# A change to a kernel

A Trainium2 kernel in raw Bass. Each change is traced through the code before it is run; then its result is given, and at the end why.

## The inputs

From the reference program:

~~~python
D_MODEL = 2048
BATCH = 1
SEQ = 512
DEPTH = 1
N_MIXERS = 3
D_INNER = D_MODEL
DIFF_HEADS = 8
DIFF_QK_DIM = D_INNER // (2 * DIFF_HEADS)
DIFF_V_DIM = 2 * DIFF_QK_DIM
MOBA_HEADS = 16
MOBA_HEAD_DIM = D_INNER // MOBA_HEADS
MOBA_BLOCK = 256
MOBA_TOPK = 3
MOBA_Q_CHUNK = 32
FOX_HEADS = 16
FOX_HEAD_DIM = D_INNER // FOX_HEADS
FORGET_W_SCALE = 0.1
FORGET_B_MIN = 2.0
FORGET_B_MAX = 5.0
REL_BUCKETS = 32
REL_MAX_DIST = 128
REL_HEADS = 16
Q_BLOCK = 128
LN_EPS = 1e-5
RMS_EPS = 1e-5
NEG = -1e30
DN_ALPHA = (2.0 * DEPTH) ** 0.25
DN_BETA = (8.0 * DEPTH) ** -0.25
kernel_name = "hybrid_diff_moba_fox_deepnorm"
~~~

The reference program's inputs, by name, type and shape:

~~~text
x: float32 [1, 512, 2048]
rel_bias: float32 [32, 16]
w_in_0: float32 [2048, 8192]
lam_q1_0: float32 [128]
lam_k1_0: float32 [128]
lam_q2_0: float32 [128]
lam_k2_0: float32 [128]
subln_g_0: float32 [256]
w_out_0: float32 [2048, 2048]
ln_g_0: float32 [2048]
ln_b_0: float32 [2048]
w_in_1: float32 [2048, 8192]
w_out_1: float32 [2048, 2048]
ln_g_1: float32 [2048]
ln_b_1: float32 [2048]
w_in_2: float32 [2048, 8208]
b_f_2: float32 [16]
w_out_2: float32 [2048, 2048]
ln_g_2: float32 [2048]
ln_b_2: float32 [2048]
w_in_3: float32 [2048, 8192]
lam_q1_3: float32 [128]
lam_k1_3: float32 [128]
lam_q2_3: float32 [128]
lam_k2_3: float32 [128]
subln_g_3: float32 [256]
w_out_3: float32 [2048, 2048]
ln_g_3: float32 [2048]
ln_b_3: float32 [2048]
~~~

## The kernel

This version passes the check below. Parts that the changes do not touch are left out, as marked.

~~~python
from contextlib import ExitStack
import math
import concourse.bass as bass
import numpy as np
from concourse import mybir
ALU = mybir.AluOpType
ACT = mybir.ActivationFunctionType
F32 = mybir.dt.float32
F32R = mybir.dt.float32r
P = 128
SEQ = 512
D = 2048
PAIRS = 8
PW = D // PAIRS
HD = PW // 2
ST = SEQ // P
XK = 2
KT = D // P
X_UNITS = [slice(0, 1), slice(1, 2), *(slice(k, k + XK) for k in range(2, KT, XK))]
QK = 4
QUARTERS = 4 * 4
VZ = 2 * 4
VK = KT // (QUARTERS - VZ)
QE = QK * PW
EARLY = 4
RING = 4
# ... lines 27 to 29 left out
SK = 4
HALF_SEQ = SEQ // 2
BLOCKS = KT // (2 * SK)
PHASE = 7 * BLOCKS
SLOTS = 2 * PHASE
A_TILES = ST * (ST + 1) // 2
A_AT = 2816
NC = 512
HC = NC // 2
CHUNKS = D // NC
OK = QE // NC
OQ = KT // OK
# ... lines 42 to 47 left out
EPS = 1e-5
MASKED = -1e30
LOWEST = -3.0e38
def diff_layer(nc, x, rel_bias, lam_q1, lam_k1, lam_q2, lam_k2, subln_g, ln_g, ln_b, x_cols, w_in_tiles,
               w_out_tiles, out):
    with ExitStack() as ctx:
        def sb(name, shape, dt=F32):
# ... lines 55 to 60 stand in the diff
        sums_low = nc.alloc_sbuf_tensor_at("sums_low", [P, KT, SEQ], F32R, offset=big_at)
        r_rows = big[:].rearrange("p (s d) -> p s d", s=ST)
        g = big[:].rearrange("p (k s) -> p k s", k=KT)
# ... lines 64 to 70 stand in the diff
        v = operands[:, 0:2 * QE].rearrange("p (l t e) -> p l t e", l=2, t=ST)
        kT = operands[:, 2 * QE:4 * QE].rearrange("p (l h s) -> p l h s", l=2, h=2)
        aT = operands[:, 4 * QE:6 * QE].rearrange("p (b l s) -> p b l s", b=2, l=2)
        w_late = [*(operands[:, 2 * i * QE:2 * (i + 1) * QE] for i in range(2)),
                  *(x_extra[:, 2 * i * QE:2 * (i + 1) * QE] for i in range(2))]
        kept_out = nc.alloc_sbuf_tensor_at("kept_out", [P, 2 * QE], F32, offset=operands_at + 4 * 4 * QE)
        kept_products = kept_out[:].rearrange("p (i s n) -> p i s n", i=2, s=2)
        res_other = kept_out[:].rearrange("p (s n) -> p s n", s=ST)
        scratch = sb("scratch", [P, 2 * D])
# ... lines 80 to 90 left out
        out_raw_second = [scratch[:, at:at + QE] for at in (1024, 2048, 3072, 0)]
# ... lines 92 to 94 left out
        ln_g_all, ln_b_all = scratch[:, 0:D], scratch[:, D:2 * D]
        bias = sb("bias", [P, 2, SEQ])
        x_res = sb("x_res", [P, ST, NC])
        kept_first, kept_fifth, kept_sum = (x_res[:, i].rearrange("p (g n) -> p g n", g=2) for i in range(3))
        ident = sb("ident", [P, P])
        table = sb("table", [16, BUCKETS])
        lam_sum = sb("lam_sum", [P, 2])
# ... lines 102 to 126 left out
        att = ctx.enter_context(nc.psum_tensor("att", [P, 4, 512], F32))
# ... lines 128 to 132 left out
        def first_pair(p):
            return isinstance(p, int) and p == 0
# ... lines 135 to 176 left out
        first_v_moved = sem("first_v_moved")
# ... lines 178 to 188 left out
        quarter_done = sem("quarter_done")
# ... lines 190 to 202 left out
        max_ready = sem("max_ready")
# ... lines 204 to 206 left out
        mix_ready = sem("mix_ready")
        a_ready = sem("a_ready")
        x_summed = sem("x_summed")
        sum_hi = sem("sum_hi")
        x_sums_ready = sem("x_sums_ready")
        t_ready = sem("t_ready")
        first_kept = sem("first_kept")
# ... lines 214 to 221 stand in the diff
        a_turned = sem("a_turned")
        aT_done = sem("aT_done")
        gated_turned = sem("gated_turned")
        g_stored = sem("g_stored")
        g_loaded = sem("g_loaded")
        g_first_loaded = sem("g_first_loaded")
        g_summed = sem("g_summed")
# ... lines 229 to 268 left out
        def ring(n):
            return n % RING
        def slots_before(p):
            return 0 if first_pair(p) else p * SLOTS + QUARTERS - SLOTS
# ... lines 273 to 276 left out
        def phase_number(p, h):
            return phases_before(p) + h
# ... lines 279 to 283 left out
        def wait_pair_raw(eng, p, a):
# ... lines 285 to 292 left out
            else:
                eng.wait_ge(t_ready, BLOCKS * f + c + 1)
# ... lines 295 to 305 left out
        def out_raw_view(u):
            if u == PLAIN_LAST:
                return raw_plain_last
            at = step_and_lane(u)
# ... lines 310 to 313 left out
        def wait_out_raw(eng, u):
            phases = 2 * (PAIRS - 1)
            at = step_and_lane(u)
            if u == PLAIN_LAST:
                eng.wait_ge(plain_last_loaded, 16)
            elif at is None or at[0] == 0:
                i, use = ring_use(u)
                per_phase = LOADED[0][1] if i < BLOCKS else LOADED[1][1]
                eng.wait_ge(raw_loaded[i], 16 * (QUARTERS // RING + phases * per_phase + use + 1))
            else:
                step, j = at
                i = lane_raw(j)
                if RAW_OF[step] == 0:
                    per_phase = ADDED[2][1] if i < BLOCKS else ADDED[4][1]
                    eng.wait_ge(raw_added[i], 16 * (phases * per_phase + OUT_ADDED.index(step) + 1))
                elif step == 4:
# ... lines 330 to 332 left out
        def ready_count(u):
            return TOTAL + SPLIT_ORDER.index(u) + 1
        def out_region(step):
            row, col = REGIONS[step]
            return att[:, 2 - 2 * col:4 - 2 * col] if row == 0 else proj[:, 2 * col:2 * col + 2]
        def g_sum_raw(q, i):
            k = SK * q + (2 * SK if i in (0, 3) else 0)
            return g[:, k:k + SK, 0:HALF_SEQ] if i in (1, 3) else g[:, k:k + SK, HALF_SEQ:SEQ]
        def g_sum(q, i, part):
            if i == 1:
                at = sums_low[:, 2 * SK + SK * part:2 * SK + SK * (part + 1)].rearrange("p k s -> p (k s)")
            elif i == 0:
                at = operands[:, 2 * QE * (1 - part):2 * QE * (2 - part)]
            else:
                at = x_extra[:, 2 * QE * part:2 * QE * (part + 1)]
            return at[:, q * QE:(q + 1) * QE].rearrange("p (k s) -> p k s", k=SK)
        def half_banks(h, col):
            bank = 2 * (col if h == 0 else 1 - col)
            return proj[:, bank:bank + 2].rearrange("p b (c n) -> p b c n", c=2)
# ... lines 352 to 357 stand in the diff
            k = 0 if i < 2 else 2 * SK
            return xg_split[:, i % 2, k:k + SK, HALF_SEQ:SEQ]
        def x_block(of, c, block):
            k = 2 * SK * c + SK * (block % 2)
            return of[:, k:k + SK, HALF_SEQ:SEQ] if block >= 2 else of[:, k:k + SK, 0:HALF_SEQ]
        def x_operand(step, c):
            kind, i = X_OF[step]
            if kind == "block":
                return [x_block(xg_split[:, l], c, i) for l in range(2)]
            return [sum_high(c, i), x_block(sums_low[:], c, SUM_AT[i])]
        def chunk_part(j):
            return (j - QK) % 2, (j - QK) // 2 + 1
        def a_tiles(t):
            return slice(t * (t + 1) // 2, (t + 1) * (t + 2) // 2)
        def turned_a(p, t):
            return aT_blocks.rearrange("p b (n c) -> p n b c", c=B)[:, a_tiles(t)]
        def split_a(t, part):
            return aT[:, t % 2, part, 0:(t + 1) * P].rearrange("p (n b c) -> p n b c", b=NB, c=B)
        def x_unit_of(k):
            return next(i for i, tiles in enumerate(X_UNITS) if tiles.start <= k < tiles.stop)
        FIRST = [slice(0, PW), slice(PW, 2 * PW)]
        SECOND = slice(2 * PW, QE)
        FIRST_V, FIRST_Z = slice(2 * PW, 3 * PW), slice(3 * PW, QE)
        def split_view(n_static, part):
            return w_split[:, ring(n_static), part]
        def out_split_view(u, part):
            if LATE <= u < LATE + RING:
                return w_late[u - LATE][:, part * QE:(part + 1) * QE]
            return w_split[:, ring(u), part]
# ... lines 387 to 389 left out
        block = ctx.enter_context(nc.Block())
        @block.sync
        def _(sp):
            def w_out_tile(c, i):
                return w_out_tiles[(c * OQ + i) * P:(c * OQ + i + 1) * P, :]
            def load_x(i):
                tiles = X_UNITS[i]
                sp.dma_start(x_raw[:, tiles], x_cols[:, tiles]).then_inc(x_loaded[i], 16)
            def load_in(j):
# ... lines 399 to 401 left out
                sp.dma_start(w_raw[:, ring(j)], w_in_tiles[tile * P:(tile + 1) * P, :]
                             ).then_inc(raw_loaded[ring(j)], 16)
            def load_after(p, j):
                h, step, c = step_of(j)
                sp.wait_ge(w_ready, slots_before(p) + j + 1)
# ... lines 407 to 409 left out
                else:
                    ahead, block = LOAD_AFTER[step]
# ... lines 412 to 493 left out
        def _(pool):
# ... lines 495 to 529 left out
            def add_block(p, h, step):
                for c in range(BLOCKS):
                    i, block = RAW_OF[step] + c, ADD_AFTER[step]
# ... lines 533 to 579 left out
            for s in range(ST):
# ... lines 581 to 587 left out
                if s == ST - 1:
                    first, second = (r_rows[:, s, cols] for cols in LAST_POOL)
# ... lines 590 to 592 left out
                    nc.gpsimd.tensor_tensor(first, first, ln_b_all[:, LAST_POOL[0]], ALU.add).then_inc(pool_rows_ready, 1)
                    pool.wait_ge(act_normed, len(POOL_PIECES) * s + 3)
                    nc.gpsimd.tensor_tensor(second, ln_b_all[:, LAST_POOL[1]], second, ALU.subtract).then_inc(pool_rows_ready, 1)
                else:
                    for i, cols in enumerate(POOL_PIECES):
                        part = r_rows[:, s, cols]
                        pool.wait_ge(act_normed, len(POOL_PIECES) * s + i + 1)
                        nc.gpsimd.tensor_tensor(part, part, ln_g_all[:, cols], ALU.mult).then_inc(pool_scaled, 1)
                        pool.wait_ge(pool_scaled, len(POOL_PIECES) * s + i + 1)
                        nc.gpsimd.tensor_tensor(part, part, ln_b_all[:, cols], ALU.add).then_inc(pool_rows_ready, 1)
        @block.scalar
        def _(act):
            def split_first(a):
                act.wait_ge(raw_loaded[ring(a)], 16 * (a // RING + 1))
                if a > LEAD:
                    act.wait_ge(quarter_done, a - LEAD)
                nc.scalar.activation(split_view(a, 0), w_raw[:, ring(a)], ACT.Copy).then_inc(w_hi, 1)
            def split_in(p, a):
                wait_pair_raw(act, p, a)
                act.wait_ge(quarter_done, slots_before(p) + a - LEAD)
                nc.scalar.activation(split_view(a, 0), pair_raw(a), ACT.Copy).then_inc(w_hi, 1)
            def split_out(u):
                wait_out_raw(act, u)
                if u < LATE:
                    act.wait_ge(quarter_done, TOTAL + u - LEAD)
                elif u < LATE + RING:
                    act.wait_ge(quarter_done, TOTAL + product_unit(5, 0))
                else:
                    act.wait_ge(quarter_done, TOTAL + u - LEAD - RING)
                nc.scalar.activation(out_split_view(u, 0), out_raw_view(u), ACT.Copy).then_inc(w_hi, 1)
            def split_hi_at(p, j):
                a = j + LEAD
                if first_pair(p):
# ... lines 626 to 629 left out
                elif a < SLOTS:
                    split_in(p, a)
                elif last_pair(p):
                    split_out(a - SLOTS)
                else:
                    split_in(p + 1, a - SLOTS)
            def x_sum_hi(c, i):
                act.wait_ge(x_summed, 4 * c + SUM_ORDER.index(i) + 1)
                if c == 1:
                    act.wait_ge(quarter_done, EARLY if i < 2 else VZ + 6)
                nc.scalar.activation(sum_high(c, i), x_block(x_raw, c, SUM_AT[i]), ACT.Copy).then_inc(sum_hi, 1)
# ... lines 641 to 649 stand in the diff
            def first_qk(c):
                for e in range(2):
                    act.wait_ge(quarter_done, VZ + 1 + c)
                    if c == 0:
                        nc.scalar.activation(qT[:, 0, e], proj[:, e], ACT.Copy, scale=SCALE).then_inc(q_hi, 1)
                    else:
                        nc.scalar.activation(kT[:, 0, e], proj[:, 2 + e], ACT.Copy).then_inc(k_hi, 1)
            def qk_head(p, e):
                act.wait_ge(corner_done if e == 1 else lower_done, phase_number(p, 0) + 1)
                if e == 1:
                    act.wait_ge(upper_done, phase_number(p, 0) + 1)
                    act.wait_ge(av_done, p * ST)
                else:
                    act.wait_ge(quarter_done, slots_before(p) + PHASE)
                nc.scalar.activation(kT[:, 0, e], proj[:, 2 * e + 1], ACT.Copy).then_inc(k_hi, 1)
                nc.scalar.activation(qT[:, 0, e], proj[:, 2 * e], ACT.Copy, scale=SCALE).then_inc(q_hi, 1)
            def first_vz():
                act.wait_ge(scores_done, ST)
                for s in range(ST):
                    act.wait_ge(*((vz_done, s + 1) if s < ST - 1 else (quarter_done, QUARTERS)))
                    nc.scalar.activation(silu_z[:, s], att[:, s, PW:2 * PW], ACT.Tanh, scale=0.5)
                    nc.scalar.activation(v[:, 0, s], att[:, s, 0:PW], ACT.Copy).then_inc(vz_hi, 1)
            def z_halves(p):
                act.wait_ge(upper_done, phase_number(p, 1) + 1)
                act.wait_ge(corner_done, phase_number(p, 1) + 1)
                for g in range(2):
                    nc.scalar.activation(silu_z[:, g::2], half_banks(1, 1)[:, g], ACT.Tanh, scale=0.5).then_inc(z_hi, 1)
            def v_halves(p):
                act.wait_ge(scores_done, p * ST + ST)
                act.wait_ge(lower_done, phase_number(p, 1) + 1)
                for g in range(2):
                    nc.scalar.activation(v[:, 0, g::2], half_banks(1, 0)[:, g], ACT.Copy).then_inc(v_hi, 1)
# ... lines 682 to 687 left out
            def aT_split(p, t):
# ... lines 689 to 691 left out
                nc.scalar.activation(split_a(t, 0), turned_a(p, t), ACT.Copy).then_inc(aT_hi, 1)
            def copy_low(p, t):
# ... lines 694 to 696 left out
                nc.scalar.activation(gated[:, t], av[:, t % 2, 1], ACT.Copy).then_inc(low_copied, 1)
# ... lines 698 to 743 left out
            def first_slot(j):
                if j == VZ + 2:
                    first_qk(1)
                split_hi_at(0, j)
                if j == VZ + 1:
                    first_qk(0)
                for c, i in X_SUM_STEPS.get(j, ()):
                    x_sum_hi(c, i)
                if 11 <= j < 15:
# ... lines 753 to 763 stand in the diff
                if j == PHASE:
                    qk_head(p, 0)
                if j in SCORE_SLOTS:
                    exps(p, SCORE_SLOTS.index(j))
                if j == SLOTS - 3:
                    z_halves(p)
                if j == SLOTS - 2 and last_pair(p):
                    g_split_hi(I_ORDER[0])
            def g_split_hi(i):
                if i == OQ - 1:
                    act.wait_ge(g_ready, 2 * PAIRS)
                if i in G_FIRST:
                    act.wait_ge(quarter_done, TOTAL - SLOTS + PHASE + 5 * BLOCKS)
                    act.wait_ge(g_first_loaded, 16 * len(G_FIRST))
                else:
                    act.wait_ge(quarter_done, TOTAL)
                    act.wait_ge(g_loaded, 16 * (PAIRS - 1 - len(G_FIRST)))
                nc.scalar.activation(xg_split[:, 0, 2 * i:2 * i + 2], g[:, 2 * i:2 * i + 2],
                                     ACT.Copy).then_inc(g_hi, 1)
            def first_split(i):
                act.wait_ge(raw_loaded[i], 16)
                nc.scalar.activation(split_view(i, 0), w_raw[:, i], ACT.Copy).then_inc(w_hi, 1)
            def second_split(i):
                act.wait_ge(raw_loaded[i], 16)
                nc.scalar.activation(w_split[:, i, 0, SECOND], w_raw[:, i, SECOND], ACT.Copy).then_inc(w_hi, 1)
            act.wait_ge(x_loaded[0], 16)
            nc.scalar.activation(xg_split[:, 0, 0, 0:SEQ // 2], x_raw[:, 0, 0:SEQ // 2], ACT.Copy).then_inc(xT_hi, 1)
            act.wait_ge(first_loaded, 16)
            nc.scalar.activation(w_split[:, 0, 0, FIRST[1]], w_raw[:, 0, FIRST[1]], ACT.Copy).then_inc(first_k_hi, 1)
            act.wait_ge(raw_loaded[0], 16)
            nc.scalar.activation(w_split[:, 0, 0, FIRST_V], w_raw[:, 0, FIRST_V], ACT.Copy).then_inc(w_hi, 1)
            xT_split(1)
            act.wait_ge(third_loaded, 16)
            nc.scalar.activation(w_split[:, 1, 0, 0:2 * PW], w_raw[:, 1, 0:2 * PW], ACT.Copy).then_inc(third_hi, 1)
# ... lines 798 to 818 left out
            def g_sum_hi_of(q, i):
                act.wait_ge(g_summed, G_SUMS.index((q, i)) + 1)
# ... lines 821 to 824 left out
                elif i == 2:
                    act.wait_ge(quarter_done, TOTAL + product_unit(2, 0))
                nc.scalar.activation(g_sum(q, i, 0), g_sum_raw(q, i), ACT.Copy).then_inc(g_sum_hi, 1)
            def keep_first_out():
                act.wait_ge(quarter_done, TOTAL + PLAIN_LAST)
# ... lines 830 to 877 left out
            for c in range(CHUNKS - 1):
                last = nc.scalar.activation(g_banks[:, c], ln_g_all[:, c * NC:(c + 1) * NC], ACT.Copy)
            last.then_inc(ln_moved, 1)
            for s in range(ST - 1):
                act.wait_ge(shift_ready, s + 1)
                for cols in POOL_PIECES:
                    part = r_rows[:, s, cols]
                    nc.scalar.activation(part, part, ACT.Identity, scale=r_std[:, s:s + 1],
                                         bias=shift[:, s:s + 1]).then_inc(act_normed, 1)
                for i, cols in enumerate(POOL_PIECES):
                    act.wait_ge(pool_rows_ready, len(POOL_PIECES) * s + i + 1)
                    act.dma_start(out[0, s * P:(s + 1) * P, cols], r_rows[:, s, cols]).then_inc(out_stored, 16)
            s = ST - 1
            act.wait_ge(r_ready, CHUNKS * ST - ST + 1)
            nc.scalar.activation(b_bank, ln_b_all[:, LAST_COLS], ACT.Copy).then_inc(ln_moved, 1)
            act.wait_ge(neg_ready, 1)
            act.wait_ge(mv_ready, ST)
            nc.scalar.activation(diag, neg_ident, ACT.Copy, scale=mean_var[:, s, 0:1]).then_inc(diag_ready, 1)
            first, second = (r_rows[:, s, cols] for cols in LAST_POOL)
# ... lines 897 to 903 left out
            nc.scalar.activation(second, second, ACT.Copy, scale=r_std[:, s:s + 1]).then_inc(act_normed, 1)
            for i, cols in enumerate(LAST_POOL):
                act.wait_ge(pool_rows_ready, len(POOL_PIECES) * s + i + 1)
                act.dma_start(out[0, s * P:(s + 1) * P, cols], r_rows[:, s, cols]).then_inc(out_stored, 16)
        @block.vector
        def _(dve):
            def split_in(p, a):
                dve.wait_ge(w_hi, slots_before(p) + a + 1)
                nc.vector.tensor_tensor(split_view(a, 1), pair_raw(a), split_view(a, 0).bitcast(F32),
                                        ALU.subtract).then_inc(w_ready, 1)
            def w_sum_at(p, j):
# ... lines 915 to 917 left out
                if step == 2:
                    wait_pair_raw(dve, p, h * PHASE + BLOCKS + c)
                    nc.vector.tensor_tensor(w_raw[:, RAW_OF[3] + c], w_raw[:, RAW_OF[3] + c], w_raw[:, RAW_OF[1] + c],
                                            ALU.add).then_inc(t_ready, 1)
            def split_out(u):
                dve.wait_ge(w_hi, ready_count(u))
                nc.vector.tensor_tensor(out_split_view(u, 1), out_raw_view(u),
                                        out_split_view(u, 0).bitcast(F32), ALU.subtract).then_inc(w_ready, 1)
            def split_lo_at(p, j):
                a = j + LEAD
                if first_pair(p):
# ... lines 929 to 932 left out
                elif a < SLOTS:
                    split_in(p, a)
                elif last_pair(p):
# ... lines 936 to 938 left out
            def x_sum(c, i):
                a11, a12, a21, a22 = (x_block(x_raw, c, n) for n in range(4))
                if i == 0:
                    dve.wait_ge(xT_ready, len(X_UNITS) if c == 1 else x_unit_of(2 * SK - 1) + 1)
                    nc.vector.tensor_tensor(a22, a21, a22, ALU.subtract).then_inc(x_summed, 1)
                elif i == 2:
                    nc.vector.tensor_tensor(a21, a21, a11, ALU.subtract).then_inc(x_summed, 1)
                elif i == 1:
                    dve.wait_ge(x_summed, 4 * c + SUM_ORDER.index(0) + 1)
                    nc.vector.tensor_tensor(a11, a22, a11, ALU.subtract).then_inc(x_summed, 1)
                else:
                    dve.wait_ge(x_summed, 4 * c + SUM_ORDER.index(1) + 1)
                    nc.vector.tensor_tensor(a12, a12, a11, ALU.add).then_inc(x_summed, 1)
            def x_sum_lo(c, i):
                dve.wait_ge(sum_hi, 4 * c + SUM_SPLITS.index(i) + 1)
                nc.vector.tensor_tensor(x_block(sums_low[:], c, SUM_AT[i]), x_block(x_raw, c, SUM_AT[i]),
                                        sum_high(c, i).bitcast(F32), ALU.subtract).then_inc(x_sums_ready, 1)
            def keep_sum(p, h):
                n = phase_number(p, h) + 1
# ... lines 958 to 967 stand in the diff
                dve.wait_ge(fifth_less, phase_number(p, h) + 1)
                dve.wait_ge(quarter_done, slots_before(p) + h * PHASE + 5 * BLOCKS)
# ... lines 970 to 982 stand in the diff
                nc.vector.tensor_tensor(xg_split[:, 1, tiles], x_raw[:, tiles], xg_split[:, 0, tiles].bitcast(F32),
                                        ALU.subtract).then_inc(xT_ready, 1)
            def first_qk(c):
                for e in range(2):
                    if c == 0:
                        dve.wait_ge(q_hi, e + 1)
                        nc.vector.scalar_tensor_tensor(qT[:, 1, e], proj[:, e], SCALE, qT[:, 0, e].bitcast(F32),
                                                       ALU.mult, ALU.subtract).then_inc(q_moved, 1)
                    else:
                        dve.wait_ge(k_hi, e + 1)
                        nc.vector.tensor_tensor(kT[:, 1, e], proj[:, 2 + e], kT[:, 0, e].bitcast(F32),
                                                ALU.subtract).then_inc(k_moved, 1)
            def qk_head(p, e):
                n = 2 * p + (1 if e == 1 else 2)
                dve.wait_ge(k_hi, n)
                nc.vector.tensor_tensor(kT[:, 1, e], proj[:, 2 * e + 1], kT[:, 0, e].bitcast(F32),
                                        ALU.subtract).then_inc(k_moved, 1)
                dve.wait_ge(q_hi, n)
                nc.vector.scalar_tensor_tensor(qT[:, 1, e], proj[:, 2 * e], SCALE, qT[:, 0, e].bitcast(F32),
                                               ALU.mult, ALU.subtract).then_inc(q_moved, 1)
            def first_vz(s):
                dve.wait_ge(vz_hi, s + 1)
                nc.vector.tensor_tensor(v[:, 1, s], att[:, s, 0:PW], v[:, 0, s].bitcast(F32), ALU.subtract)
                twice_silu(silu_z[:, s], att[:, s, PW:2 * PW]).then_inc(first_v_moved, 1)
# ... lines 1007 to 1010 left out
            def v_halves(p):
                for g in range(2):
                    dve.wait_ge(v_hi, 2 * p + g - 1)
                    nc.vector.tensor_tensor(v[:, 1, g::2], half_banks(1, 0)[:, g], v[:, 0, g::2].bitcast(F32),
                                            ALU.subtract).then_inc(v_moved, 1)
            def twice_silu(tanh, z):
                return nc.vector.scalar_tensor_tensor(tanh, tanh, 1.0, z, ALU.add, ALU.mult)
            def logits_of(p, t):
# ... lines 1019 to 1026 left out
                if t == 0:
                    nc.vector.tensor_tensor(logits[:, :, 0:P], score_tile(p, 0)[:, :, 1], bias[:, :, (ST - 1) * P:SEQ],
                                            ALU.add).then_inc(low_added, 1)
                    dve.wait_ge(low_added, p + 1)
                dve.sem_inc(tile_begun, 1)
                for h in range(2):
                    nc.vector.tensor_tensor_reduce(
# ... lines 1034 to 1036 left out
                        op0=ALU.add, op1=ALU.max, accum_out=row_max[:, h:h + 1]).then_inc(max_ready, 1)
                dve.wait_ge(max_ready, (p * ST + t + 1) * 2)
# ... lines 1039 to 1059 left out
            def aT_split(p, t):
                dve.wait_ge(aT_hi, p * ST + t + 1)
                nc.vector.tensor_tensor(split_a(t, 1), turned_a(p, t), split_a(t, 0).bitcast(F32),
                                        ALU.subtract).then_inc(aT_ready, 1)
            def add_low(p, t):
                dve.wait_ge(low_copied, p * ST + t + 1)
                nc.vector.tensor_tensor(gated[:, t], av[:, t % 2, 0], gated[:, t], ALU.add).then_inc(o_ready, 1)
            def gate(p, t):
# ... lines 1068 to 1072 left out
                dve.wait_ge(first_v_moved, ST)
# ... lines 1074 to 1104 left out
            def first_slot(j):
# ... lines 1106 to 1113 left out
                if j + LEAD >= QUARTERS:
                    w_sum_at(0, j + SLOTS - QUARTERS)
                for c, i in X_SUM_STEPS.get(j, ()):
                    x_sum_lo(c, i)
                if j in (11, 12):
                    combine(0, j - 11)
                if j == VZ + 1:
# ... lines 1121 to 1126 stand in the diff
                    combine(p, ST - 1)
                if j == PHASE:
                    finish_lower(p, 0)
                split_lo_at(p, j)
                if j in SCORE_SLOTS[:-1]:
                    combine(p, SCORE_SLOTS.index(j))
                if j == PHASE:
                    qk_head(p, 0)
                if r == 4 * BLOCKS:
                    keep_sum(p, h)
                if r == 4 * BLOCKS + 1:
                    less_sum(p, h)
# ... lines 1139 to 1144 stand in the diff
                if j == SCORE_SLOTS[-1] + (1 if last_pair(p) else 2):
                    turn_a(p)
                if j == SLOTS - 2:
                    z_halves(p)
                    if last_pair(p):
                        g_split_lo(I_ORDER[0])
                if not (last_pair(p) and j + LEAD >= SLOTS):
                    w_sum_at(p, j)
            def g_split_lo(i):
                dve.wait_ge(g_hi, I_ORDER.index(i) + 1)
                tiles = slice(2 * i, 2 * i + 2)
                nc.vector.tensor_tensor(xg_split[:, 1, tiles], g[:, tiles], xg_split[:, 0, tiles].bitcast(F32),
                                        ALU.subtract).then_inc(g_split, 1)
            def first_split(i):
                dve.wait_ge(w_hi, i + 1)
                nc.vector.tensor_tensor(split_view(i, 1), w_raw[:, ring(i)], split_view(i, 0).bitcast(F32),
                                        ALU.subtract).then_inc(w_ready, 1)
            def second_split(i):
                dve.wait_ge(w_hi, i + 1)
                nc.vector.tensor_tensor(w_split[:, i, 1, SECOND], w_raw[:, i, SECOND],
                                        w_split[:, i, 0, SECOND].bitcast(F32), ALU.subtract).then_inc(w_ready, 1)
# ... lines 1166 to 1168 left out
            nc.vector.tensor_copy(xg_split[:, 0, 0, SEQ // 2:], x_raw[:, 0, SEQ // 2:]).then_inc(first_x_hi, 1)
            dve.wait_ge(first_loaded, 16)
            for e in range(2):
                cols = slice(e * P, (e + 1) * P)
                nc.vector.tensor_copy(w_split[:, 0, 0, cols], w_raw[:, 0, cols]).then_inc(first_q_hi, 1)
# ... lines 1174 to 1176 left out
            for c in range(2):
                if c == 1:
                    dve.wait_ge(first_k_hi, 1)
                nc.vector.tensor_tensor(w_split[:, 0, 1, FIRST[c]], w_raw[:, 0, FIRST[c]],
                                        w_split[:, 0, 0, FIRST[c]].bitcast(F32), ALU.subtract).then_inc(first_ready, 1)
            dve.wait_ge(raw_loaded[0], 16)
            nc.vector.tensor_copy(w_split[:, 0, 0, FIRST_Z], w_raw[:, 0, FIRST_Z]).then_inc(first_z_hi, 1)
# ... lines 1184 to 1187 left out
            nc.vector.tensor_tensor(w_split[:, 1, 1, 0:2 * PW], w_raw[:, 1, 0:2 * PW],
                                    w_split[:, 1, 0, 0:2 * PW].bitcast(F32), ALU.subtract).then_inc(third_ready, 1)
# ... lines 1190 to 1192 left out
            for j in range(QUARTERS):
# ... lines 1194 to 1199 left out
                if j == 6:
                    dve.wait_ge(small_loaded, 64)
                    for i in range(2):
                        nc.vector.tensor_tensor_reduce(
                            out=lam_prod[:, i], in0=lam_vecs[:, i], in1=lam_vecs[:, 2 + i], scale=1.0, scalar=0.0,
                            op0=ALU.mult, op1=ALU.add, accum_out=lam_sum[:, i:i + 1]).then_inc(lam_sums, 1)
# ... lines 1206 to 1336 left out
            for s in range(ST - 1):
# ... lines 1338 to 1347 left out
                for i, cols in enumerate(VECTOR_PIECES):
                    part = r_rows[:, s, cols]
# ... lines 1350 to 1370 left out
            for bank, cols in zip(mean_banks, MEAN_PIECES):
                last = nc.vector.tensor_tensor(bank, r_rows[:, s, cols], bank_cols(g_banks, cols), ALU.mult)
# ... lines 1373 to 1379 left out
            part = r_rows[:, s, LAST_COLS]
# ... lines 1381 to 1392 left out
        def _(pe):
            def mm(dst, lhsT, rhs, start, stop):
                return nc.tensor.matmul(dst, lhsT, rhs, start=start, stop=stop, skip_group_check=True)
            def mixed_unit(k):
                x_hi, x_lo = xg_split[:, 0, k], xg_split[:, 1, k]
                first = k == 0
# ... lines 1399 to 1435 left out
                for s in range(ST):
                    last = mm(att[:, s], x_hi[:, rows[s]], w_lo_part, False, False)
                last.then_inc(quarter_done, 1)
            def quarter(j):
                c, part = chunk_part(j)
                pe.wait_ge(w_ready, j + 1)
                w = [split_view(j, l).rearrange("p (k n) -> p k n", k=QK) for l in range(2)]
                for kk in range(QK):
                    k = part * QK + kk
                    x_hi, x_lo = xg_split[:, 0, k], xg_split[:, 1, k]
                    final = k == KT - 1
                    if c == 0 and k == X_UNITS[x_unit_of(k)].start:
                        pe.wait_ge(xT_ready, x_unit_of(k) + 1)
                    for e in range(2):
                        cols = slice(e * P, (e + 1) * P)
                        dst = proj[:, 2 * c + e]
                        mm(dst, w[0][:, kk, cols], x_hi, False, False)
                        mm(dst, w[0][:, kk, cols], x_lo, False, False)
                        last = mm(dst, w[1][:, kk, cols], x_hi, False, final)
                last.then_inc(quarter_done, 1)
            def product(p, j):
                h, step, c = step_of(j)
                pe.wait_ge(w_ready, slots_before(p) + j + 1)
                if h == 0 and X_OF[step][0] == "sum":
                    pe.wait_ge(x_sums_ready, 4 * c + SUM_SPLITS.index(X_OF[step][1]) + 1)
                if c == 0:
                    if h == 0 and step == 0:
                        pe.wait_ge(z_moved, 2 * p)
                        pe.wait_ge(max_ready, p * (2 * ST) - 2)
                    elif h == 0 and step == 1:
                        pe.wait_ge(v_moved, 2 * p)
# ... lines 1467 to 1488 stand in the diff
                        else:
                            mm(dst, xs[0][:, kk, part], w[0][:, kk], first, False)
                            mm(dst, xs[0][:, kk, part], w[1][:, kk], False, False)
                            last = mm(dst, xs[1][:, kk, part], w[0][:, kk], False, final)
                last.then_inc(quarter_done, 1)
            def vz_part(j):
                part = j - VZ
                pe.wait_ge(w_ready, j + 1)
                w = [split_view(j, l).rearrange("p (k n) -> p k n", k=VK) for l in range(2)]
                for s in range(ST):
                    rows = slice(s * P, (s + 1) * P)
                    dst = att[:, s]
                    for kk in range(VK):
                        k = part * VK + kk
                        x_hi, x_lo = xg_split[:, 0, k, rows], xg_split[:, 1, k, rows]
                        mm(dst, x_hi, w[0][:, kk], False, False)
                        mm(dst, x_hi, w[1][:, kk], False, False)
                        last = mm(dst, x_lo, w[0][:, kk], False, k == KT - 1)
                    if s == ST - 1:
                        last.then_inc(quarter_done, 1)
                    elif j == QUARTERS - 1:
                        last.then_inc(vz_done, 1)
            def scores_of(p, t):
                if t == 0:
                    pe.wait_ge(k_moved, 2 * p + 2)
# ... lines 1514 to 1519 stand in the diff
                rows = slice(t * P, (t + 1) * P)
                for h in range(2):
                    if t == 0:
                        dst = score_tile(p, t)[:, h, 0]
                        mm(score_tile(p, t)[:, h], qT[:, 0, h, rows], kT[:, :, h, 0:n], True, False)
                    else:
                        dst = score_tile(p, t)[:, h, 0:n]
                        mm(dst, qT[:, 0, h, rows], kT[:, 0, h, 0:n], True, False)
                        mm(dst, qT[:, 0, h, rows], kT[:, 1, h, 0:n], False, False)
                    last = mm(dst, qT[:, 1, h, rows], kT[:, 0, h, 0:n], False, True)
                last.then_inc(scores_done, 1)
            def weigh_v(p, tiles):
                pe.wait_ge(first_v_moved, ST)
# ... lines 1533 to 1537 left out
                for t in tiles:
                    for kt in range(t + 1):
                        mm(av[:, t % 2], aT[:, t % 2, 0, cols[kt]], v[:, :, kt], kt == 0, False)
                for t in tiles:
                    for kt in range(t + 1):
                        last = mm(av[:, t % 2, 0], aT[:, t % 2, 1, cols[kt]], v[:, 0, kt], False, kt == t)
                    last.then_inc(av_done, 1)
# ... lines 1545 to 1572 left out
            def out_product(c, i, s, w_hi_part, w_lo_part, first, final):
                dst = (proj if c == 0 else att)[:, s]
                for kk in range(OK):
# ... lines 1576 to 1582 left out
                    last = mm(dst, g_lo_part, wh, False, final and kk == OK - 1)
                return last
            def out_plain(u):
# ... lines 1586 to 1588 left out
                for s in range(ST):
                    if u == 0:
                        pe.wait_ge(z_moved if s < 2 else v_moved, 2 * PAIRS + s % 2 - 1)
                    last = out_product(0, I_ORDER[k], s, out_split_view(u, 0), out_split_view(u, 1), u == 0, u == PLAIN_LAST)
                last.then_inc(quarter_done, 1)
            def out_block(u):
                step, j = step_and_lane(u)
                pe.wait_ge(w_ready, ready_count(u))
                kind, i = X_OF[step]
                if kind == "sum":
                    pe.wait_ge(g_sum_ready, G_SUM_SPLITS.index((j // 2, i)) + 1)
# ... lines 1600 to 1611 left out
                for s in range(2):
                    dst = out_region(step)[:, s]
                    for kk in range(OK):
                        if kind == "sum":
                            xs = [g_sum(j // 2, i, l)[:, j % 2 * OK + kk, s * P:(s + 1) * P] for l in range(2)]
                        else:
                            at = (i // 2) * HALF_SEQ + s * P
                            xs = [xg_split[:, l, i % 2 * 2 * SK + j * OK + kk, at:at + P] for l in range(2)]
                        first = step < 4 and j == 0 and kk == 0
                        final = step in (1, 4, 5, 6) and j == RING - 1 and kk == OK - 1
                        mm(dst, xs[0], w[0][:, kk], first, False)
                        mm(dst, xs[0], w[1][:, kk], False, False)
                        last = mm(dst, xs[1], w[0][:, kk], False, final)
                last.then_inc(quarter_done, 1)
# ... lines 1626 to 1632 left out
            for s in range(ST):
                if s < 2:
                    pe.wait_ge(r_ready, ST + s + 1)
                elif s == 2:
# ... lines 1637 to 1639 left out
                for m in range(OQ):
                    if s == 0:
                        pe.wait_ge(w_ready, ready_count(LATE + m))
                    last = out_product(CHUNKS - 1, m, s, out_split_view(LATE + m, 0), out_split_view(LATE + m, 1),
                                       m == 0 and s < ST - 1, m == OQ - 1)
                last.then_inc(tile_done, 1)
# ... lines 1646 to 1648 left out
            for bank, cols in zip(mean_banks, MEAN_PIECES):
                mm(bank, diag, ln_g_all[:, cols], False, True).then_inc(mean_taken, 1)
SWAP = 16 * NB * NB
RAW_OF = [0, 2, 0, 0, 2, 0, 2]
LOADED = {0: (1, 1), 1: (1, 2), 6: (2, 2)}
ADDED = {2: (1, 2), 4: (1, 1), 5: (2, 2)}
REGIONS = [(0, 0), (0, 1), (1, 1), (1, 0), (1, 1), (1, 0), (0, 0)]
X_OF = [("block", 0), ("sum", 3), ("sum", 0), ("sum", 1), ("sum", 2), ("block", 3), ("block", 1)]
LOAD_AFTER = {4: (0, 2), 5: (1, 0), 6: (1, 3)}
ADD_AFTER = {0: 1, 1: 1, 3: 2}
OPENING = [QUARTERS + 4 * c + block for block in (0, 3) for c in range(BLOCKS)]
SUM_AT = [3, 0, 2, 1]
SUM_ORDER = [0, 2, 1, 3]
SUM_SPLITS = [0, 1, 2, 3]
X_SUMS_AT = {6: [(0, 0), (0, 2)], 7: [(0, 1), (0, 3)], 8: [(1, 0), (1, 2)], 9: [(1, 1), (1, 3)]}
# ... lines 1664 to 1669 stand in the diff
G_STEPS = {0: 4, 1: 5, 2: 2, 3: 3, 4: 6, 8: 7}
PLAIN_LAST = 11
PLAIN_UNITS = [*range(OQ - 1), PLAIN_LAST]
PRODUCTS = range(OQ - 1, OQ - 1 + RING)
LATE = 36
SPLITS_AT = [[u + LEAD] for u in range(29)] + [[32], [33, 36], [34, 37], [35, 38], [39, 40], [41], [42], [43]]
SPLIT_ORDER = [*range(LEAD), *(t for splits in SPLITS_AT for t in splits)]
# ... lines 1677 to 1679 left out
G_SUMS = [at for u in sorted(G_SUMS_AT) for at in G_SUMS_AT[u]]
G_SUM_SPLITS = [at for u in sorted(G_SUM_SPLITS_AT) for at in G_SUM_SPLITS_AT[u]]
VECTOR_PIECES = [slice(c * NC, (c + 1) * NC) for c in range(CHUNKS - 1)]
POOL_PIECES = [slice(6 * D // 8, 7 * D // 8), slice(7 * D // 8, D)]
EARLY_COLS = float(D - NC)
LAST_COLS = slice(D - NC, D)
LAST_VECTOR = [slice(i * HC, (i + 1) * HC) for i in range(4)]
LAST_POOL = [slice(4 * HC, 5 * HC), slice(5 * HC, 6 * HC)]
# ... lines 1688 to 1690 left out
def _bucket_runs():
    dist = SEQ - 1 - np.arange(SEQ)
# ... lines 1693 to 1697 left out
    edges = [0, *(i for i in range(1, SEQ) if bucket[i] != bucket[i - 1]), SEQ]
# ... lines 1699 to 1741 left out
~~~

## The check

Each version is built for the chip and then run in the instruction-level simulator with its race detector on. The run must end, and the outputs must be finite and agree with the reference within bounds. A version can fail by a data race, a semaphore race, a deadlock, NaN or inf, wrong values, a read of memory that it has not written, or a refusal by the build. The simulator fills memory that was never written with NaN and refuses most reads of bytes that still belong to an earlier tile.

## Change 1, to the kernel above

~~~diff
--- before.py
+++ after.py
@@ -55,6 +55,7 @@
             return ctx.enter_context(nc.sbuf_tensor(name, shape, dt))
         def sem(name):
             return ctx.enter_context(nc.semaphore(name))
+        split_at = -(-nc.sbuf_base // 32) * 32
         xg_split = sb("xg_split", [P, 2, KT, SEQ], F32R)
         big_at = nc.sbuf_base
         big = sb("big", [P, D * ST])
@@ -64,7 +65,10 @@
         x_raw = g
         w_raw = sb("w_raw", [P, RING, QE])
         w_split = sb("w_split", [P, RING, 2, QE], F32R)
+        extra_at = nc.sbuf_base
         x_extra = sb("x_extra", [P, 4 * QE], F32R)
+        span_floats = (nc.sbuf_base - split_at) // 4
+        split_span = nc.alloc_sbuf_tensor_at("split_span", [P, span_floats], F32R, offset=split_at)
         operands_at = nc.sbuf_base
         operands = sb("operands", [P, 6 * QE], F32R)
         qT = operands[:, 0:2 * QE].rearrange("p (l h s) -> p l h s", l=2, h=2)
@@ -214,8 +218,9 @@
         fifth_kept = sem("fifth_kept")
         sum_kept = sem("sum_kept")
         fifth_less = sem("fifth_less")
-        first_more = sem("first_more")
-        first_less = sem("first_less")
+        fifth_low = sem("fifth_low")
+        sum_less = sem("sum_less")
+        lower_begun = sem("lower_begun")
         upper_done = sem("upper_done")
         corner_done = sem("corner_done")
         lower_done = sem("lower_done")
@@ -352,6 +357,20 @@
         def region_of(h, step):
             row, col = REGIONS[step]
             return half_banks(h, col)[:, :, row]
+        wide_banks = att[:, 0:2].rearrange("p b (l n) -> p b l n", l=2)
+        def both_x(step, c, kk):
+            kind, i = X_OF[step]
+            block = SUM_AT[i] if kind == "sum" else i
+            k = 2 * SK * c + SK * (block % 2) + kk
+            at = HALF_SEQ if block >= 2 else 0
+            if kind == "block":
+                return xg_split[:, :, k, at:at + HALF_SEQ]
+            low = (big_at - split_at) // 4 + k * SEQ + at
+            if c == 0:
+                high = (extra_at - split_at) // 4 + i * QE + kk * HALF_SEQ
+            else:
+                high = (i % 2 * KT + (0 if i < 2 else 2 * SK) + kk) * SEQ + HALF_SEQ
+            return bass.AP(split_span, min(low, high), [[span_floats, P], [abs(high - low), 2], [1, HALF_SEQ]])
         def sum_high(c, i):
             if c == 0:
                 return x_extra[:, i * QE:(i + 1) * QE].rearrange("p (k n) -> p k n", k=SK)
@@ -641,9 +660,9 @@
             def keep_first(p, h):
                 act.wait_ge(quarter_done, slots_before(p) + h * PHASE + BLOCKS)
                 nc.scalar.activation(kept_first, region_of(h, 0), ACT.Copy).then_inc(first_kept, 1)
-            def keep_fifth(p, h):
+            def take_fifth_low(p, h):
                 act.wait_ge(quarter_done, slots_before(p) + h * PHASE + 3 * BLOCKS)
-                nc.scalar.activation(kept_fifth, region_of(h, 2), ACT.Copy).then_inc(fifth_kept, 1)
+                nc.scalar.activation(kept_fifth, wide_banks[:, :, 1], ACT.Copy).then_inc(fifth_low, 1)
             def xT_split(i):
                 act.wait_ge(x_loaded[i], 16)
                 nc.scalar.activation(xg_split[:, 0, X_UNITS[i]], x_raw[:, X_UNITS[i]], ACT.Copy).then_inc(xT_hi, 1)
@@ -753,11 +772,11 @@
                     exps(0, j - 11)
             def slot(p, j):
                 h, r = j // PHASE, j % PHASE
+                if r == 3 * BLOCKS:
+                    take_fifth_low(p, h)
                 split_hi_at(p, j)
                 if r == BLOCKS:
                     keep_first(p, h)
-                if r == 3 * BLOCKS:
-                    keep_fifth(p, h)
                 late_steps(p - 1, j)
                 if j == 11:
                     qk_head(p, 1)
@@ -958,10 +977,12 @@
                 dve.wait_ge(first_kept, n)
                 dve.wait_ge(quarter_done, slots_before(p) + h * PHASE + 4 * BLOCKS)
                 nc.vector.tensor_tensor(kept_sum, region_of(h, 3), kept_first, ALU.add).then_inc(sum_kept, 1)
+            def keep_fifth(p, h):
+                dve.wait_ge(fifth_low, phase_number(p, h) + 1)
+                nc.vector.tensor_tensor(kept_fifth, wide_banks[:, :, 0], kept_fifth, ALU.add).then_inc(fifth_kept, 1)
             def less_sum(p, h):
                 n = phase_number(p, h) + 1
                 dve.wait_ge(fifth_kept, n)
-                nc.vector.tensor_tensor(kept_first, kept_first, kept_fifth, ALU.add).then_inc(first_more, 1)
                 dve.wait_ge(sum_kept, n)
                 nc.vector.tensor_tensor(kept_fifth, kept_fifth, kept_sum, ALU.subtract).then_inc(fifth_less, 1)
             def finish_upper(p, h):
@@ -970,13 +991,16 @@
                 nc.vector.tensor_tensor(region_of(h, 1), region_of(h, 1), kept_fifth, ALU.add).then_inc(upper_done, 1)
             def finish_corner(p, h):
                 dve.wait_ge(quarter_done, slots_before(p) + h * PHASE + 5 * BLOCKS)
-                dve.wait_ge(first_more, phase_number(p, h) + 1)
-                nc.vector.tensor_tensor(kept_first, kept_first, region_of(h, 4), ALU.subtract).then_inc(first_less, 1)
-                nc.vector.tensor_tensor(region_of(h, 4), region_of(h, 4), kept_sum, ALU.subtract).then_inc(corner_done, 1)
+                nc.vector.tensor_tensor(kept_sum, kept_sum, region_of(h, 4), ALU.subtract).then_inc(sum_less, 1)
+                nc.vector.tensor_tensor(region_of(h, 4), region_of(h, 4), kept_fifth, ALU.add).then_inc(corner_done, 1)
+            def begin_lower(p, h):
+                dve.wait_ge(sum_less, phase_number(p, h) + 1)
+                dve.wait_ge(quarter_done, slots_before(p) + h * PHASE + 6 * BLOCKS)
+                nc.vector.tensor_tensor(kept_sum, wide_banks[:, :, 0], kept_sum, ALU.add).then_inc(lower_begun, 1)
             def finish_lower(p, h):
-                dve.wait_ge(first_less, phase_number(p, h) + 1)
+                dve.wait_ge(lower_begun, phase_number(p, h) + 1)
                 dve.wait_ge(quarter_done, slots_before(p) + (h + 1) * PHASE)
-                nc.vector.tensor_tensor(region_of(h, 5), region_of(h, 5), kept_first, ALU.add).then_inc(lower_done, 1)
+                nc.vector.tensor_tensor(region_of(h, 5), wide_banks[:, :, 1], kept_sum, ALU.add).then_inc(lower_done, 1)
             def xT_split(i):
                 dve.wait_ge(xT_hi, i + 1)
                 tiles = X_UNITS[i]
@@ -1121,6 +1145,8 @@
                     first_qk(0)
             def slot(p, j):
                 h, r = j // PHASE, j % PHASE
+                if r == 3 * BLOCKS:
+                    keep_fifth(p, h)
                 if j in SCORE_SLOTS:
                     logits_of(p, SCORE_SLOTS.index(j))
                 if j == SCORE_SLOTS[-1] + 1:
@@ -1139,6 +1165,8 @@
                 if r == 5 * BLOCKS:
                     finish_upper(p, h)
                     finish_corner(p, h)
+                if r == 6 * BLOCKS:
+                    begin_lower(p, h)
                 late_steps(p - 1, j)
                 if j == 11:
                     qk_head(p, 1)
@@ -1467,22 +1495,37 @@
                         pe.wait_ge(max_ready, p * (2 * ST))
                     elif step < 2:
                         pe.wait_ge(q_moved, 2 * p + step + 1)
+                    elif step == 2:
+                        if h == 0:
+                            pe.wait_ge(first_v_moved, ST)
+                        else:
+                            pe.wait_ge(lower_done, phase_number(p, 0) + 1)
                     elif step == 3:
                         pe.wait_ge(first_kept, phase_number(p, h) + 1)
-                    elif step == 4:
+                    elif step == 5:
                         pe.wait_ge(fifth_kept, phase_number(p, h) + 1)
-                    elif step == 5:
+                        if h == 1:
+                            pe.wait_ge(max_ready, p * (2 * ST) + 6)
+                    elif step == 6:
                         pe.wait_ge(sum_kept, phase_number(p, h) + 1)
-                opens = c == 0 and step < 2
+                wide = step in WIDE
+                opens = c == 0 and (step < 2 or wide)
                 closes = c == BLOCKS - 1 and step in (1, 4, 5, 6)
                 w = [split_view(j, l).rearrange("p (k n) -> p k n", k=SK) for l in range(2)]
                 xs = x_operand(step, c)
+                both_w = w_split[:, ring(j)].rearrange("p l (k n) -> p l k n", k=SK)
                 for group in range(2):
-                    dst = region_of(h, step)[:, group]
+                    dst = wide_banks[:, group] if wide else region_of(h, step)[:, group]
                     part = slice(group * P, (group + 1) * P)
                     for kk in range(SK):
                         first, final = opens and kk == 0, closes and kk == SK - 1
-                        if h == 0:
+                        if wide and h == 0:
+                            mm(dst, w[0][:, kk, part], both_x(step, c, kk), first, False)
+                            last = mm(dst[:, 0], w[1][:, kk, part], xs[0][:, kk], False, final)
+                        elif wide:
+                            mm(dst, xs[0][:, kk, part], both_w[:, :, kk], first, False)
+                            last = mm(dst[:, 0], xs[1][:, kk, part], w[0][:, kk], False, final)
+                        elif h == 0:
                             mm(dst, w[0][:, kk, part], xs[0][:, kk], first, False)
                             mm(dst, w[0][:, kk, part], xs[1][:, kk], False, False)
                             last = mm(dst, w[1][:, kk, part], xs[0][:, kk], False, final)
@@ -1514,6 +1557,8 @@
                     pe.wait_ge(q_moved, 2 * p + 2)
                     if not first_pair(p):
                         pe.wait_ge(o_ready, p * ST)
+                if t == 2 and not first_pair(p):
+                    pe.wait_ge(fifth_kept, phase_number(p, 1) + 1)
                 if t == ST - 1:
                     pe.wait_ge(max_ready, p * (2 * ST) + 4)
                 n = (t + 1) * P
@@ -1664,6 +1709,7 @@
 X_SUM_STEPS = {8: [(0, 0)], 9: [(0, 1)], 10: [(0, 2)], 11: [(0, 3)], 12: [(1, 0)], 13: [(1, 1)], 14: [(1, 2)],
                15: [(1, 3)]}
 SCORE_SLOTS = [19, 20, 22, 23]
+WIDE = (2, 5)
 AV_STEPS = {1: (0, 1), 3: (2, 3)}
 I_ORDER = [0, 1, 4, 5, 2, 3, 6, 7]
 G_FIRST = I_ORDER[:2]
~~~

### Trace

1. Hunks in order.
- Allocation: `split_at`, `extra_at`, `span_floats`, and `split_span`, a F32R alias from `xg_split` to the end of `x_extra`.
- Semaphores: `first_more` and `first_less` go; `fifth_low`, `sum_less`, `lower_begun` come.
- `wide_banks` is `att` banks 0 and 1; `both_x` builds a two-part moving operand.
- ACT: `keep_fifth` becomes `take_fifth_low` and moves ahead of `split_hi_at` at r = 6.
- DVE: new `keep_fifth` and `begin_lower`; changed `less_sum`, `finish_corner`, `finish_lower`; calls at r = 6 and r = 12.
- PE: steps 2 and 5 go to `wide_banks` with new waits; `sum_kept` moves from step 5 to step 6.
- `scores_of` gains a wait at t = 2; `WIDE = (2, 5)`.

2. Constants. KT = 16, SK = 4, so BLOCKS = 2, PHASE = 14, SLOTS = 28. From `SPLITS_AT`, where u = 28 is followed by 32, LEAD = 3. In a phase, step 2 is units 4 and 5, step 5 is units 10 and 11, and step 6 is units 12 and 13.

3. Is the algebra kept? Call the step products M0 to M6. Formerly step 4 accumulated on M2 in region (1,1), and step 5 on M3 in (1,0). The old results were upper M1+M2-M3-M0, corner M2+M4-M3-M0, lower M3+M5+M0-M4. Now `kept_fifth` = M2, then M2-M3-M0. The corner adds M4 to that, and `kept_sum` becomes M3+M0-M4. `begin_lower` and `finish_lower` add the two halves of M5. All three results match.

4. Do the halves of a wide bank add up? For h = 0, `both_x` fills 2 x 256 columns with w_hi·x_high and w_hi·x_low, and `dst[:, 0]` gains w_lo·x_high. Which half comes first does not matter, since both are summed. For h = 1, `both_w[:, :, kk]` is `[P, 2, 256]` from the hi and lo parts, plus x_lo·w_hi into half 0. Three terms each time, as before. The output is 512 fp32 columns, one bank per group, which is the PSUM page's limit in the Trainium skill.

5. Are the written-bits right? `opens` is true at c = 0, kk = 0 for wide steps, and that first matmul covers the whole bank. The next one adds on half 0, and c = 1 adds throughout. Step 4 now meets row 1 of the col 1 banks with bits cleared by step 1's start and not set since, because step 2 no longer writes there. It overwrites, giving pure M4. Step 3 finds row 1 of col 0 clear after step 0. Sound.

6. The `both_x` address arithmetic. Bytes per partition: `xg_split` 65536, `big` 32768, `w_raw` 16384, `w_split` 32768, `x_extra` 16384. The total is 163840, so `span_floats` = 40960. `big_at` is float 16384 and `extra_at` is float 36864. Step 2 is ("sum", 0) with SUM_AT 3.
- c = 0, kk = 0: low = 16384 + 4·512 + 256 = 18688, which is `sums_low[:, 4, 256:]`. High = 36864, `x_extra` at 0. Difference 18176.
- c = 0, kk = 3: low 20224, high 37632, difference 17408, end 37888 < 40960.
- c = 1, kk = 0: low 22784, high 256, which is `xg_split[:, 0, 0, 256:]`, as `sum_high(1, 0)` gives. Difference 22528.

The Trainium skill's SBUF page says that dim 0 must step one row, which 40960 does, and that a later step of 32768 fails; these are smaller. Step 5 is ("block", 3), a plain slice of `xg_split`.

7. Who writes those bytes before the read? `x_sum_hi` writes the high part and `x_sum_lo` the low part, under other names at the same addresses. The PE's retained `x_sums_ready` wait follows both, since `x_sum_lo` waits on `sum_hi`. `split_span` owns no bytes itself, like `sums_low` over `big`. The one assumption is that `xg_split` starts at `split_at`; the allocator's alignment is not printed, though `big_at` takes `nc.sbuf_base` directly and all sizes are multiples of 32.

8. Who else uses `att` banks 0 and 1? The definitions of `score_tile` and `av` are left out. Their waits bear on it: t = 3 waits `max_ready` +4, t = 0 waits `o_ready`, and t = 2 waits only for the fifth. This fits t = 0 and t = 1 one bank each in 2 and 3, t = 2 in 0:2, t = 3 and `av` in 2:4. That is an inference, not a printed line.

9. Step 2, h = 0. The first pair's `att` data is covered by `first_v_moved` ≥ 4. The previous pair's step 5 data is read by `finish_lower(p-1, 1)`. Step 1 waits `v_moved` 2p, and `v_halves` on ACT waits that `lower_done` before DVE moves v. Ordered. For h = 1 the wait on `lower_done` of phase 0 is direct.

10. Score tile t = 2 against the wide banks. It waits for `fifth_kept` of (p, 1), the last read of step 2's banks. Step 5 at slot 24 then waits `max_ready` 8p+6: 14 for p = 1, the first pair's 8 plus three tiles of two. After the last pair, `out_plain` unit 0 waits the final `v_moved`, which follows `lower_done`, before `out_block` touches `att`.

11. Can the new waits deadlock? At r = 6 ACT waits for six units, the same count as the following `split_hi_at` (a - LEAD = j). DVE waits `fifth_low` at the start of slot 6 or 20, where it soon needs ACT's slot-6 `w_hi` anyway. At slot 20, ACT has needed only tile 0 of the maxima, made in DVE slot 19. PE step 5 at slots 10 and 24 needs DVE slot 6 or 20. The t = 3 and t = 2 logits sit at DVE slots 23 and 22. The PE's exact score slots are left out; DVE slot 22 has logits 2 before the split for unit 25, so tile 2 must be issued before that unit. A placement between units 24 and 25 would cycle.

12. Proj bank conflicts. `keep_sum` reads col 0 after eight units; step 4 is in col 1, step 5 in `att`, and step 6 in col 0 now waits `sum_kept`. `keep_first` still guards step 3. Dropping `fifth_kept` at step 4 is safe because nobody reads region (1,1) for M2 any longer. `finish_lower` writes col 0 only after all 14 units. `take_fifth_low` and `keep_fifth` share banks on two engines, but `fifth_low` orders them.

13. SBUF hazards. `kept_fifth` is rewritten by ACT in the next phase while `finish_corner` now reads it later. ACT waits `corner_done` itself in `qk_head(p, 1)` at slot 11 and in `z_halves` at slot 25, both before the next r = 6. `kept_first` is last read by `keep_sum`, and step 6 waits that. `less_sum` waits `fifth_kept` and `sum_kept`; `finish_corner` reads `kept_fifth` after the `fifth_less` wait; `begin_lower` waits `sum_less`; `finish_lower` waits `lower_begun`. Every same-engine read after write has its semaphore, as the VectorE page requires.

14. Operands. Each new DVE instruction takes one PSUM and one SBUF input, all fp32 `[P, 2, 256]`, within the one-PSUM-input rule. Net semaphores grow by one; the total is left out, so no sum is formed.

15. Weighing. No printed line gives a fault. The riskiest access is the PE's wide write into `att` 0:2, closed by `pe.wait_ge(max_ready, p * (2 * ST) + 6)`, by `fifth_kept` in `scores_of`, and by `lower_done`. Remaining doubt lies in the hidden `att` layout (a bank race) and the `split_span` alias. The forecast is a pass.

Verdict before the run: it passes the check (chance of passing: 80 in 100).

### Result

The version read memory that it had not written, or went out of bounds.

~~~text
RuntimeError: Attempt to read data for sbuf tensor split_span_50 (id: 12) accessed memory that's potentially conflicting with
  - sums_low_49 (line 62, 
~~~

## Trying a fix

The message, cut after "(line 62,", says that a read through `split_span_50` met bytes belonging to `sums_low_49`. `x_sum_lo` writes the low sums through `sums_low`; the `bass.AP(split_span, ...)` in `both_x`, added by the change, reads them under another name. For c = 0, kk = 0 that is float 18688. Step 7 of the trace saw the names differ and checked only addresses and order. `big` and `sums_low` also overlap, but the printed reads of each use the name that last wrote the bytes. The high halves slip alike: `x_sum_hi` writes `x_extra` for c = 0 and `xg_split` for c = 1. Writers and readers need one owner. Rebinding the three names as views of `split_span` covers every use, including the h = 1 reads through `x_operand`; rerouting `both_x` alone cannot join two tensors.

~~~diff
--- before.py
+++ after.py
@@ -70,4 +70,8 @@
         span_floats = (nc.sbuf_base - split_at) // 4
         split_span = nc.alloc_sbuf_tensor_at("split_span", [P, span_floats], F32R, offset=split_at)
+        low_float, extra_float = (big_at - split_at) // 4, (extra_at - split_at) // 4
+        xg_split = split_span[:, 0:2 * KT * SEQ].rearrange("p (l k s) -> p l k s", l=2, k=KT)
+        sums_low = split_span[:, low_float:low_float + KT * SEQ].rearrange("p (k s) -> p k s", k=KT)
+        x_extra = split_span[:, extra_float:extra_float + 4 * QE]
         operands_at = nc.sbuf_base
         operands = sb("operands", [P, 6 * QE], F32R)
~~~

Low and high sums are now written and read through `split_span`, so ownership agrees while `both_x` keeps its wide operand. The views start at floats 0, 16384 and 36864 and take no new space. `x_sum_lo` already interleaves `x_raw` and `sums_low` blocks, which suggests ownership by element. Left-out lines might need a tensor handle rather than a view, and the hidden `att` score layout could still show a second fault. A pass is more likely than not. Chance of passing: 79 in 100.

The patched version passed the check.

The run bears out the ownership cause: with `xg_split`, `sums_low` and `x_extra` rebound as views of `split_span`, the check passes. The order of instructions and the waits stay as they were, and so do the addresses if `xg_split` starts at `split_at`, so the patch satisfies the checker and changes no data flow; the patched version was not run on a chip. No part of the change is given up. The three rebindings were tested only together.

## Why change 1 failed

The deciding rule is inferred from the check's text and the message: most reads must go through the tensor under which the bytes were last written. Before the change, `x_operand` took both parts through the names that their writers used.

By the code only the checker objects. The addresses agree if `xg_split` starts at `split_at`, the steps stay below 32768, and `x_sums_ready` orders the writes before the read. No chip run shows it.

The trace in hindsight. Step 7 went wrong. It compares `split_span` with "`sums_low` over `big`" without checking who writes through each name, and calls the start of `xg_split` "the one assumption". `x_sum_lo` writes through `sums_low` and `x_operand` reads through it; in the failing version no printed line writes through `split_span`.

Step 15 named the `split_span` alias only as remaining doubt and ranked the `att` write above it. Its sentence "No printed line gives a fault" is false: the printed `bass.AP(split_span, ...)` does. Step 6's numbers recount correctly, but equal addresses settle what a chip reads, not what this checker accepts. Steps 3 to 5 and 9 to 14 do not bear on this fault.

To carry over. When a change adds an overlaid tensor with `alloc_sbuf_tensor_at` and reads through it, check for every byte read that its last write went through that same tensor or a view of it. Correct addresses and semaphores do not satisfy this simulator's ownership check.
